# A change to a kernel

A Trainium2 kernel in raw Bass for eight cores. Each change is traced through the code before it is run; then its result is given, and at the end why.

## The inputs

From the reference program:

~~~python
D_MODEL = 1024
BATCH = 1
SEQ = 512
DEPTH = 1
CHUNK = 64
ATT_HEADS = 16
ATT_KV_HEADS = 2
ATT_HEAD_DIM = 64
ATT_GROUP = ATT_HEADS // ATT_KV_HEADS
WINDOW = 128
WINDOW_CHUNKS = WINDOW // CHUNK
ATT_Q_W = ATT_HEADS * ATT_HEAD_DIM
ATT_KV_W = ATT_KV_HEADS * ATT_HEAD_DIM
DN_HEADS = 8
DN_KEY_DIM = 128
DN_VAL_DIM = 128
DN_QK_W = DN_HEADS * DN_KEY_DIM
DN_V_W = DN_HEADS * DN_VAL_DIM
CONV_K = 4
CONV_W = 2 * DN_QK_W + DN_V_W
N_BRANCHES = 2
IN_SPLITS = (ATT_Q_W, ATT_KV_W, ATT_KV_W, CONV_W, DN_HEADS, DN_HEADS, DN_V_W, N_BRANCHES * D_MODEL)
IN_COLS = sum(IN_SPLITS)
D_FF = 4 * D_MODEL
EPS = 1e-6
NEG_BIG = -1e30
kernel_name = "hybrid_swa_sink_gated_deltanet_block"
_drawn_inputs = setup_inputs
def setup_inputs(seed: int = 0) -> dict:
    key = jax.random.key(seed)
    ks = jax.random.split(key, 16)
    f32 = jnp.float32
    def normal(k, shape, scale):
        return jax.random.normal(k, shape, f32) * scale
    x = normal(ks[0], (BATCH, SEQ, D_MODEL), 1.0)
    norm_mix_w = 1.0 + normal(ks[1], (DEPTH, D_MODEL), 0.02)
    w_in = normal(ks[2], (DEPTH, D_MODEL, IN_COLS), D_MODEL ** -0.5)
    b_gate = normal(ks[3], (DEPTH, N_BRANCHES * D_MODEL), 0.02)
    attn_sinks = normal(ks[4], (DEPTH, ATT_HEADS), 0.5)
    conv_w = normal(ks[5], (DEPTH, CONV_K, CONV_W), CONV_K ** -0.5)
    a_log = jnp.log(jax.random.uniform(ks[6], (DEPTH, DN_HEADS), f32, 1.0, 16.0))
    dt = jnp.exp(jax.random.uniform(ks[7], (DEPTH, DN_HEADS), f32, math.log(1e-3), math.log(1e-1)))
    dt_bias = dt + jnp.log(-jnp.expm1(-dt))
    dn_norm_w = 1.0 + normal(ks[8], (DEPTH, DN_VAL_DIM), 0.02)
    w_branch_attn = normal(ks[9], (DEPTH, ATT_Q_W, D_MODEL), ATT_Q_W ** -0.5)
    w_branch_delta = normal(ks[10], (DEPTH, DN_V_W, D_MODEL), DN_V_W ** -0.5)
    w_out = normal(ks[11], (DEPTH, D_MODEL, D_MODEL), D_MODEL ** -0.5)
    norm_mlp_w = 1.0 + normal(ks[12], (DEPTH, D_MODEL), 0.02)
    w_mlp_up = normal(ks[13], (DEPTH, D_MODEL, D_FF), D_MODEL ** -0.5)
    w_mlp_down = normal(ks[14], (DEPTH, D_FF, D_MODEL), 0.5 * D_FF ** -0.5)
    final_norm_w = 1.0 + normal(ks[15], (D_MODEL,), 0.02)
    return {"x": x, "norm_mix_w": norm_mix_w, "w_in": w_in, "b_gate": b_gate,
            "attn_sinks": attn_sinks, "conv_w": conv_w, "a_log": a_log, "dt_bias": dt_bias,
            "dn_norm_w": dn_norm_w, "w_branch_attn": w_branch_attn,
            "w_branch_delta": w_branch_delta, "w_out": w_out, "norm_mlp_w": norm_mlp_w,
            "w_mlp_up": w_mlp_up, "w_mlp_down": w_mlp_down, "final_norm_w": final_norm_w}
def setup_inputs(seed=0):
    import zlib
    import numpy as np
    out = dict(_drawn_inputs(seed))
    spreads = {}
    factors = {'norm_mix_w': 4.726,
     'b_gate': 8.0,
     'attn_sinks': 8.0,
     'dn_norm_w': 8.0,
     'norm_mlp_w': 18.808,
     'final_norm_w': 8.08}
    for name, (base, spread) in spreads.items():
        noise = np.random.default_rng([zlib.crc32(name.encode()), seed]).standard_normal(out[name].shape)
        drawn = base * np.exp(spread * noise) if base else spread * noise
        out[name] = __import__('jax').numpy.asarray(drawn.astype(out[name].dtype))
    for name, factor in factors.items():
        out[name] = (out[name] * factor).astype(out[name].dtype)
    return out
~~~

## The kernel

This version passes the check below. Parts that the changes do not touch are left out, as marked.

~~~python
import math
from contextlib import ExitStack
import concourse.bass as bass
from concourse import mybir
from concourse.alu_op_type import AluOpType as ALU
F32 = mybir.dt.float32
F32R = mybir.dt.float32r
ACT = mybir.ActivationFunctionType
AX_X = mybir.AxisListType.X
CORES = 8
P = 128
D = 1024
S = 512
KT = D // P
C = 64
HD = 64
NH = 8
NB = S // P
B32 = 32
FF = 4096
EPS = 1e-6
NEG = -1e30
LN_Q_SCALE = -0.5 * math.log(128)
COL_Q, COL_K, COL_V, COL_CONV = 0, 1024, 1152, 1280
COL_BETA = COL_CONV + 3 * D
COL_DZ = COL_BETA + 2 * NH
COL_GATE = COL_DZ + D
CONSTS = {}
N_CONST = 0
# ... lines 30 to 33 left out
PAR = {}
# ... lines 35 to 38 left out
N_PAR = _at
SLOTS = {}
# ... lines 41 to 45 left out
N_SLOTS = _at
ACC_BANK = {"kv": 3, "aq": 3, "dq": 6, "dq_b": 7, "ga": 3, "gd": 5, "dz": 4, "bra": 0, "brd": 1, "out": 0, "up0": 1,
            "up1": 0, "up2": 1, "up3": 0, "down": 1}
ACCS = list(ACC_BANK)
N_ACC_ACT = ACCS.index("bra")
def done(acc):
    acc = acc.removesuffix("_b")
    return SLOTS[acc] + (16 if acc == "down" else 1 if acc == "kv" else 4)
RING_0 = 6
X_BACK = 20
GROW = [(11, (("late_ring", 0), ("raw", 0))),
        (29, (("arg", 0), ("vtmp", 0))),
        (31, (("dinv", 0),)),
        (34, (("x", 0), ("v", 0), ("tt", 0))),
        (37, (("x", 2 * D), ("v", 2 * D), ("k", 2 * D), ("tt", 2 * D)))]
ADDED = [place for _, places in GROW for place in places]
RING_SIZE = RING_0 + len(ADDED)
SLOT = 2 * D
N_SMALL = 640
N_KV = 16
RK = 2
MAP = {}
_at = 0
for _n, _w in (("x", KT * S), ("k", NH * S), ("v", NB * NH * P), ("raw", RK * D), ("vtmp", 2 * S),
               ("own", KT * P), ("sub", 3 * D), ("arg", 2 * D), ("qt", NH * C), ("att", 2 * S + P),
               ("zaq", S), ("dz", S), ("ga", S), ("gd", S), ("x1", S), ("yt", S),
               ("const", N_CONST), ("par", N_PAR), ("wbd", KT * B32), ("small", N_SMALL), ("ring", RING_0 * SLOT)):
    MAP[_n] = _at
    _at += _w
ARENA = _at
EARLY = 2 * KT * S + 2 * RK * D + 2 * P
LATE = {}
# ... lines 78 to 83 left out
LATE_N = _at
def build(nc, x_t, x_own, w_kv, w_bd, w_own, params, row_params, consts, scr_l, scr_x, out):
    with ExitStack() as ctx:
        def sem(name):
            return ctx.enter_context(nc.semaphore(name))
        arena = ctx.enter_context(nc.sbuf_tensor("arena", [P, ARENA], F32))
        with ExitStack() as early:
            h_hi = early.enter_context(nc.sbuf_tensor("h_hi", [P, KT, S], F32R))
            h_lo = early.enter_context(nc.sbuf_tensor("h_lo", [P, KT, S], F32R))
            w_hi = early.enter_context(nc.sbuf_tensor("w_hi", [P, RK, D], F32R))
            w_lo = early.enter_context(nc.sbuf_tensor("w_lo", [P, RK, D], F32R))
            ident_r = early.enter_context(nc.sbuf_tensor("ident_r", [P, P], F32R))
            mask_r = early.enter_context(nc.sbuf_tensor("mask_r", [P, P], F32R))
        late = ctx.enter_context(nc.sbuf_tensor("late", [P, LATE_N], F32))
        ps = ctx.enter_context(nc.psum_tensor("ps", [P, 8, 512], F32))
        def flat(name, n, off=0):
            return arena[:, MAP[name] + off:MAP[name] + off + n]
        def grid(name, a, b, off=0):
            return flat(name, a * b, off).rearrange("p (a b) -> p a b", a=a)
        def lflat(name, n, off=0):
            return late[:, LATE[name] + off:LATE[name] + off + n]
        def heads(bank, n=NH):
            return ps[:, bank:bank + 2, :].rearrange("p b (h n) -> p (b h) n", n=P)
        xt = grid("x", KT, S)
        lmat = flat("x", NB * NH * P).rearrange("p (t h n) -> p t h n", t=NB, h=NH)
        tailk = lmat
        kT = grid("k", NH, S)
        vt = flat("v", NB * NH * P).rearrange("p (t h n) -> p t h n", t=NB, h=NH)
        dinv = lflat("dinv", NB * NH * C).rearrange("p (t h n) -> p t h n", t=NB, h=NH)
        raw = grid("raw", RK, D)
        vtmp = grid("vtmp", 2, S)
        l_blk, x_blk, t_blk = (flat("sub", D, D * i).rearrange("p (i j) -> p i j", i=B32) for i in range(3))
        ST, R, VN = (grid("sub", NH, P, D * i) for i in range(3))
        own = grid("own", KT, P)
        arg = [grid("arg", NH, P, D * i) for i in range(2)]
        zq = lflat("zq", D)
        qT = grid("qt", NH, C)
        at = lflat("at", S).rearrange("p (h n) -> p h n", h=NH)
        zaq, dz, ga, gd, x1, yt = (flat(n, S) for n in ("zaq", "dz", "ga", "gd", "x1", "yt"))
        cst = {n: flat("const", w, o) for n, (o, w) in CONSTS.items()}
        par = {n: flat("par", w, o) for n, (o, w) in PAR.items()}
        conv_w = par["conv"].rearrange("p (b t) -> p b t", t=4)
        wbd = grid("wbd", KT, B32)
        rstd_b = flat("x1", S)
        conv_in = flat("yt", S)
        xsq = grid("v", KT, S)
        tt = lflat("tt", NB * NH * P).rearrange("p (t h n) -> p t h n", t=NB, h=NH)
        bias_a, bias_d, fnw = (lflat("bias", S, S * i) for i in range(3))
        k_dup = flat("att", 256)
        v_tok = flat("att", P, 256)
        k_t2 = flat("att", 256, 384)
        q_s = flat("att", S, 640)
        z_tmp = lflat("z", D)
        a_t = flat("k", 4 * S).rearrange("p (j c a n) -> p j c a n", j=4, c=4, a=2)
        pr = grid("arg", NH, P)
        pt = grid("arg", NH, P, D)
        at_small = [0]
        def small(n):
            at_small[0] += n
            assert at_small[0] <= N_SMALL
            return flat("small", n, at_small[0] - n)
        ones, eps_c, lnq_c, lnq2_c, zero_c = small(P), small(1), small(1), small(1), small(1)
        sp_y, sp_t = small(64), small(64)
        sp_y3, sp_t3 = (a.rearrange("p (t n) -> p t n", t=NB) for a in (sp_y, sp_t))
        beta, g, G, gb = small(32), small(32), small(32), small(32)
        ss, lnss, acol, bcol, tcol, glast = (small(32) for _ in range(6))
        ealog = small(8)
        mx, es, den = small(8), small(8), small(8)
        ego, lnq, a2, oss, lms = small(4), small(4), small(4), small(4), small(4)
        ssx, rsx = small(2), small(2)
        def ring_size(s):
            return RING_0 + sum(len(places) for first, places in GROW if first <= s)
        def ring_place(s):
            if s < RING_0:
                return s
            for first, places in GROW:
                if first <= s < first + len(places):
                    return ring_size(first - 1) + s - first
            return ring_place(s - ring_size(s))
        def ring_uses(s):
            return sum(ring_place(r) == ring_place(s) for r in range(s + 1))
        def ring(s):
            if ring_place(s) < RING_0:
                return flat("ring", SLOT, SLOT * ring_place(s))
            name, off = ADDED[ring_place(s) - RING_0]
            return (flat if name in MAP else lflat)(name, SLOT, off)
        def cols(a, n, w=P):
            return a.unsqueeze(2).to_broadcast([P, n, w])
        def mat(name, n=NH, w=P):
            return cst[name][:, 0:w].unsqueeze(1).to_broadcast([P, n, w])
        bd_rows = flat("vtmp", S, S)
        x_in = [sem(f"x_in{i}") for i in range(4)]
        par_in, const_in, rows_in, out_sent = map(
            sem, ["par_in", "const_in", "rows_in", "out_sent"])
        raw_in = [sem(f"raw_in{i}") for i in range(RK)]
        own_in = [sem(f"own_in{i}") for i in range(RING_SIZE)]
        l_out, l_in, xb_out, inv_in = map(sem, ["l_out", "l_in", "xb_out", "inv_in"])
        (init_ok, xsq_a, xsq_v, ss_mm, lnx_ok, rstd_ok, wbd_ok, hhi_ok, hlo_ok, own_ok, cr_ok, bd_mm, bd_ok, bdt_mm,
         sp_dve, sp_act, g_ok, gc_mm, gc_ok, gexp_ok) = map(sem, [
             "init_ok", "xsq_a", "xsq_v", "ss_mm", "lnx_ok", "rstd_ok", "wbd_ok", "hhi_ok", "hlo_ok", "own_ok", "cr_ok",
             "bd_mm", "bd_ok", "bdt_mm", "sp_dve", "sp_act", "g_ok", "gc_mm", "gc_ok", "gexp_ok"])
        whi_ok, w_ok, kv_mm, normed, tap, conv_ok, silu_ok, vtr_mm, vt_ok = map(
            sem, ["whi_ok", "w_ok", "kv_mm", "normed", "tap", "conv_ok", "silu_ok", "vtr_mm", "vt_ok"])
        (gram_mm, dg_ok, ssk_ok, lnss_ok, ab_ok, row_mm, e_ok, l_ok, xz_ok, sub_a, sub_b, xt_ok,
         tt0_ok, d0_ok, z_mm, z_ok, uw_mm, uw_ok, z6_mm, z6_ok, u6_mm, u6_ok, ktr_mm, tk_ok, cexp_ok) = map(sem, [
             "gram_mm", "dg_ok", "ssk_ok", "lnss_ok", "ab_ok", "row_mm", "e_ok", "l_ok", "xz_ok",
             "sub_a", "sub_b", "xt_ok", "tt0_ok", "d0_ok", "z_mm", "z_ok", "uw_mm", "uw_ok", "z6_mm", "z6_ok", "u6_mm",
             "u6_ok", "ktr_mm", "tk_ok", "cexp_ok"])
        (own_mm, acc_a, acc_v, qtr_mm, qtap, qconv_ok, q_ok, qsq_ok, qss_mm, kq_mm, aarg_ok, ae_ok,
         at_ok, ks_mm, rt_ok, r_ok, vn_mm, vn_ok, su_mm, s_ok, o_mm, oe_ok, o_ok, osq_ok, oss_ok, oa_ok, oms_ok,
         olm_ok, ot_ok, of_ok, on_ok, y_ok, ytr_mm, yt_ok) = map(sem, [
             "own_mm", "acc_a", "acc_v", "qtr_mm", "qtap", "qconv_ok", "q_ok", "qsq_ok", "qss_mm", "kq_mm",
             "aarg_ok", "ae_ok", "at_ok", "ks_mm", "rt_ok", "r_ok", "vn_mm", "vn_ok", "su_mm", "s_ok",
             "o_mm", "oe_ok", "o_ok", "osq_ok", "oss_ok", "oa_ok", "oms_ok", "olm_ok", "ot_ok", "of_ok", "on_ok",
             "y_ok", "ytr_mm", "yt_ok"])
        (kat_mm, kat_ok, qat_mm, qat_ok, sc_mm, scm_ok, mx_ok, m_ok, pe_ok, esd_ok, exp_ok, es_ok, sum_ok, den_ok,
         rden_ok, pn_ok, pt_mm, pt_ok, pv_mm, ya_ok) = map(sem, [
             "kat_mm", "kat_ok", "qat_mm", "qat_ok", "sc_mm", "scm_ok", "mx_ok", "m_ok", "pe_ok", "esd_ok", "exp_ok",
             "es_ok", "sum_ok", "den_ok", "rden_ok", "pn_ok", "pt_mm", "pt_ok", "pv_mm", "ya_ok"])
        (gbias_ok, sig_ok, mg_ok, mgt_mm, mgt_ok, sx_ok, sx_mm, lx_ok, rx_ok, xnt_mm, xnt_ok, atr_mm, at2_ok, fin_ok) = map(sem, [
             "gbias_ok", "sig_ok", "mg_ok", "mgt_mm", "mgt_ok", "sx_ok", "sx_mm", "lx_ok", "rx_ok",
             "xnt_mm", "xnt_ok", "atr_mm", "at2_ok", "fin_ok"])
        block = ctx.enter_context(nc.Block())
        @block.sync
        def _(sp):
            def load_kv(b):
                if b >= RK:
                    sp.wait_ge(w_ok, b - RK + 1)
                sp.dma_start(raw[:, b % RK, :], w_kv[b]).then_inc(raw_in[b % RK], 16)
            def load_own(*slots):
                for s in slots:
                    grown = [n for n, (first, places) in enumerate(GROW) if first <= s < first + len(places)]
                    if grown == [0]:
                        sp.wait_ge(kv_mm, N_KV)
                    elif grown == [1]:
                        sp.wait_ge(own_mm, done("dz"))
# ... lines 220 to 231 left out
            def store_l(t):
                sp.wait_ge(l_ok, 2 * t + 2)
                for b in range(4):
                    rows = slice(B32 * b, B32 * b + B32)
                    sp.dma_start(scr_l[t].rearrange("h b i j -> b i h j")[b], lmat[rows, t, :, rows]).then_inc(l_out, 16)
            sp.dma_start(flat("par", N_PAR), params).then_inc(par_in, 16)
            for i in range(4):
                sp.dma_start(xt[:, 2 * i:2 * i + 2, :], x_t[:, 2 * i:2 * i + 2, :]).then_inc(x_in[i], 16)
                if i == 0:
                    load_kv(0)
            load_kv(1)
            sp.dma_start(flat("wbd", KT * B32), w_bd).then_inc(const_in, 16)
            sp.dma_start(flat("const", N_CONST), consts).then_inc(const_in, 16)
            load_own(0)
            for b in range(2, 11):
# ... lines 247 to 257 left out
            sp.wait_ge(l_out, 16 * 4 * NB)
            sp.dma_start(flat("sub", D), scr_l.rearrange("t h b i j -> (t h b) (i j)")).then_inc(l_in, 16)
            load_kv(15)
            load_own(*range(11, 16))
            sp.dma_start(lflat("bias", 3 * S), row_params).then_inc(rows_in, 16)
            load_own(*range(16, X_BACK))
            sp.wait_ge(conv_ok, N_KV)
            sp.dma_start(x1, x_own).then_inc(rows_in, 16)
            sp.wait_ge(sub_b, B32 - 1)
            sp.dma_start(scr_x[0].rearrange("t h b i j -> (t h b) (i j)"), flat("sub", D, D)).then_inc(xb_out, 16)
            sp.wait_ge(xt_ok, 1)
            sp.dma_start(scr_x[1].rearrange("t h b i j -> (t h b) (i j)"), flat("sub", D, 2 * D)).then_inc(xb_out, 16)
            sp.wait_ge(xb_out, 32)
            sp.wait_ge(d0_ok, 1)
# ... lines 272 to 284 left out
        def _(pool):
            pool.memset(flat("sub", D, D), 0.0).then_inc(xz_ok, 1)
            pool.wait_ge(xz_ok, 1)
            pool.memset(flat("sub", D, D)[:, 0:D:B32 + 1], 1.0).then_inc(xz_ok, 1)
            def lo(b):
                pool.wait_ge(whi_ok, b + 1)
                if b >= RK:
                    pool.wait_ge(kv_mm, b - RK + 1)
                pool.tensor_tensor(w_lo[:, b % RK, :], raw[:, b % RK, :], w_hi[:, b % RK, :].bitcast(F32),
                                   ALU.subtract).then_inc(w_ok, 1)
            lo(0)
            lo(1)
# ... lines 297 to 301 left out
            pool.wait_ge(own_ok, 1)
            pool.tensor_tensor(own, own, rstd_b[:, S - P:S].unsqueeze(1).to_broadcast([P, KT, P]), ALU.mult).then_inc(own_ok, 1)
            for b in range(2, N_KV):
                lo(b)
            pool.wait_ge(kv_mm, N_KV)
            pool.memset(lflat("tt", NB * NH * P), 0.0).then_inc(tt0_ok, 1)
            pool.memset(lflat("dinv", NB * NH * C), 0.0).then_inc(d0_ok, 1)
            pool.wait_ge(q_ok, 1)
            pool.tensor_tensor(zq[:, 0:S], flat("qt", S), flat("qt", S), ALU.mult).then_inc(qsq_ok, 1)
            pool.wait_ge(rows_in, 32)
            for n, (z, b) in enumerate(((ga, bias_a), (gd, bias_d))):
# ... lines 313 to 315 left out
        def _(pe):
            ident = cst["ident"]
            def products(out_ap, lhs, rhs, first, last):
                m = None
                for n, (a, b) in enumerate(((0, 0), (0, 1), (1, 0))):
                    m = pe.matmul(out_ap, lhs[a], rhs[b], start=first and n == 0, stop=last and n == 2)
                return m
            def kv_block(b, k_tiles=range(KT)):
                if k_tiles[0] == 0:
                    pe.wait_ge(w_ok, b + 1)
                    if b >= 2:
                        pe.wait_ge(conv_ok, b - 1)
                for k in k_tiles:
                    if b == 0:
                        pe.wait_ge(hlo_ok, k + 1)
                    w = [h[:, b % RK, P * k:P * k + P] for h in (w_hi, w_lo)]
                    m = products(ps[:, b % 2, :], w, (h_hi[:, k, :], h_lo[:, k, :]), k == 0, k == KT - 1)
                if k_tiles[-1] == KT - 1:
                    m.then_inc(kv_mm, 1)
            def acc_wait(name):
                for prev in reversed(ACCS[:ACCS.index(name)]):
                    if ACC_BANK[prev] == ACC_BANK[name]:
                        n = ACCS.index(prev)
                        pe.wait_ge(*((acc_a, n + 1) if n < N_ACC_ACT else (acc_v, n - N_ACC_ACT + 1)))
                        return
            def own_rows(k):
                return own[:, k, C:P]
            def folded_t(view):
                return lambda k: view.rearrange("p (c a n) -> p c a n", c=4, a=2)[:, k % 4, k // 4, :]
            def arrived(s):
                pe.wait_ge(own_in[ring_place(s)], 16 * ring_uses(s))
                return ring(s).rearrange("p (k n) -> p k n", k=2)
            def folded(name, lhs, n_slots=4, slot0=0, total=8):
                if slot0 == 0:
                    acc_wait(name)
                for i in range(slot0, slot0 + n_slots):
                    w = arrived(SLOTS[name] + i)
                    for kk in range(2):
                        k = 2 * i + kk
                        for half in range(2):
                            m = pe.matmul(ps[64 * half:64 * half + 64, ACC_BANK[name], :], lhs(k),
                                          w[:, kk, 512 * half:512 * half + 512], start=k == 0, stop=k == total - 1)
                    m.then_inc(own_mm, 1)
            def token_squares(k_tiles):
                m = None
                for k in k_tiles:
                    pe.wait_ge((xsq_a, xsq_v)[k % 2], k // 2 + 1)
                    m = pe.matmul(ps[:, 2, :], ones, xsq[:, k, :], start=k == 0, stop=k == KT - 1)
                return m
# ... lines 365 to 376 left out
            for t in range(NB):
                m = pe.matmul(ps[:, 7, 16 * t:16 * t + 16], bd_rows[:, P * t:P * t + P], cst["sum32"],
                              start=t == 0, stop=True, skip_group_check=True)
            m.then_inc(bdt_mm, 1)
            kv_block(2)
            pe.wait_ge(own_ok, 2)
# ... lines 383 to 407 left out
            def value_rows(v):
                pe.wait_ge(silu_ok, NH + v + 1)
                pe.wait_ge(*((vt_ok, v) if v else (qat_ok, 1)))
                for t in range(NB):
                    m = pe.transpose(ps[:, 2, P * t:P * t + P], vtmp[:, v % 2, P * t:P * t + P], ident)
                m.then_inc(vtr_mm, 1)
            pe.wait_ge(gc_ok, 4)
            pe.wait_ge(cr_ok, 2)
            for t in range(NB):
                tok = slice(P * t, P * t + P)
                pe.wait_ge(silu_ok, NH)
                for h in range(NH):
                    if t and h % 4 == 0:
                        pe.wait_ge(l_ok, 2 * t - 1 + h // 4)
                    m = pe.matmul(heads(4)[:, h, :], kT[:, h, tok], kT[:, h, tok], start=h % 4 == 0, stop=True,
                                  skip_group_check=True)
                m.then_inc(gram_mm, 1)
# ... lines 425 to 460 left out
            value_rows(7)
            pe.wait_ge(conv_ok, N_KV)
            pe.wait_ge(acc_a, ACCS.index("dq_b") + 1)
            for h in range(NH):
# ... lines 465 to 470 left out
            for h in range(NH):
                pe.matmul(ps[:, 6, C * h:C * h + C], kT[:, h, S - P:S], qT[:, h, :], start=h == 0, stop=True,
                          skip_group_check=True)
            for h in range(NH):
# ... lines 475 to 490 left out
            pe.wait_ge(pt_ok, 1)
            pe.wait_ge(vt_ok, NH)
            for hl in range(2):
                for half in range(2):
# ... lines 495 to 500 left out
            def z32(tp):
                if tp:
                    pe.wait_ge(z_ok, 2 * tp)
                for a in range(2):
                    up, dn = slice(64 * a, 64 * a + 32), slice(64 * a + 32, 64 * a + 64)
                    for i in range(16):
                        t, h = 2 * tp + i // 8, i % 8
                        m = pe.matmul(ps[up, 6 + a, 32 * i:32 * i + 32], lmat[dn, t, h, up], tt[dn, t, h, dn],
                                      start=i == 0, stop=True, skip_group_check=True)
                    m.then_inc(z_mm, 1)
# ... lines 511 to 527 left out
            def z64(t):
                pe.wait_ge(uw_ok, 8)
                if t >= 2:
                    pe.wait_ge(z6_ok, t - 1)
                for h in range(NH):
                    m = pe.matmul(ps[0:64, 6 + t % 2, C * h:C * h + C], lmat[C:P, t, h, 0:C], tt[C:P, t, h, C:P],
                                  start=h == 0, stop=True, skip_group_check=True)
                m.then_inc(z6_mm, 1)
            def u64(t):
                pe.wait_ge(z6_ok, t + 1)
                if t >= 2:
                    pe.wait_ge(u6_ok, t - 1)
                zv = z_tmp.rearrange("p (q h n) -> p q h n", q=2, h=NH)[0:C, t % 2, :, :]
                for h in range(NH):
                    m = pe.matmul(ps[0:64, 2 + t % 2, C * h:C * h + C], dinv[0:C, t, h, :], zv[:, h, :],
                                  start=h == 0, stop=True, skip_group_check=True)
                m.then_inc(u6_mm, 1)
# ... lines 545 to 551 left out
            z32(1)
            folded("bra", folded_t(yt), 1, 0)
            uw32(1)
            folded("bra", folded_t(yt), 1, 1)
            pe.wait_ge(acc_a, ACCS.index("dz") + 1)
            def key_rows(t):
                if t:
                    pe.wait_ge(tk_ok, t)
                for h in range(NH):
                    m = pe.transpose(heads(4)[:, h, :], kT[:, h, P * t:P * t + P], ident)
                m.then_inc(ktr_mm, 1)
            z64(0)
# ... lines 564 to 569 left out
            def scan(t):
                if t:
                    for g_, hs in enumerate(halves):
                        pe.wait_ge(s_ok, 2 * (t - 1) + g_ + 1)
                        for h in hs:
                            m = pe.matmul(heads(4)[:, h, :], kT[:, h, P * t:P * t + P], ST[:, h, :], start=h % 4 == 0,
                                          stop=True, skip_group_check=True)
                        m.then_inc(ks_mm, 1)
                for g_, hs in enumerate(halves):
                    if t:
                        pe.wait_ge(r_ok, 2 * (t - 1) + g_ + 1)
                        pe.wait_ge(s_ok, 2 * (t - 1) + g_ + 1)
                    else:
                        pe.wait_ge(tk_ok, 3)
                    for h in hs:
                        m = pe.matmul(heads(6)[:, h, :], tt[:, t, h, :], (R[:, h, :] if t else vt[:, 0, h, :]),
                                      start=h % 4 == 0, stop=True, skip_group_check=True)
                    m.then_inc(vn_mm, 1)
# ... lines 588 to 607 left out
            m.then_inc(o_mm, 1)
            folded("bra", folded_t(yt), 1, 2)
            folded("bra", folded_t(yt), 1, 3)
            pe.wait_ge(y_ok, 1)
            for c in range(4):
# ... lines 613 to 620 left out
            pe.wait_ge(mgt_ok, 1)
            folded("out", folded_t(yt))
            def row_sums(n):
                pe.wait_ge(sx_ok, n + 1)
                pe.matmul(ps[:, 4, n:n + 1], cst["fold"], ssx[:, n:n + 1], start=True, stop=True,
                          skip_group_check=True).then_inc(sx_mm, 1)
# ... lines 627 to 631 left out
            def mlp_rows(j):
                pe.wait_ge(acc_v, 4 + j)
                if j >= 2:
                    pe.wait_ge(at2_ok, j - 1)
                for c in range(4):
                    m = pe.transpose(ps[:, 2 + j % 2, P * c:P * c + P], (zq[:, 0:S], zq[:, S:D])[j % 2][:, P * c:P * c + P],
                                     ident)
                m.then_inc(atr_mm, 1)
            for j in range(4):
                folded(f"up{j}", folded_t(dz))
                if j == 0:
                    row_sums(0)
                else:
                    mlp_rows(j - 1)
            for j in range(4):
                if j == 1:
                    mlp_rows(3)
                if j == 0:
                    pe.wait_ge(at2_ok, 3)
                if j == 3:
                    pe.wait_ge(at2_ok, 4)
                folded("down", lambda k: a_t[:, k // 8, k % 4, (k // 4) % 2, :], 4, 4 * j, 32)
            row_sums(1)
        @block.scalar
        def _(act):
            def hi(b):
                act.wait_ge(raw_in[b % RK], 16 * (b // RK + 1))
                if b >= RK:
                    act.wait_ge(kv_mm, b - RK + 1)
                act.activation(w_hi[:, b % RK, :], raw[:, b % RK, :], ACT.Copy).then_inc(whi_ok, 1)
            def copy_acc(name, dst):
                act.wait_ge(own_mm, done(name))
                act.activation(dst, ps[:, ACC_BANK[name], :], ACT.Copy).then_inc(acc_a, 1)
            def silu(b):
                act.wait_ge(conv_ok, b + 1)
                v = kT[:, b, :] if b < NH else vtmp[:, b % 2, :]
                act.activation(v, v, ACT.Silu).then_inc(silu_ok, 1)
            act.preload_act_table_set("natural_log_exp_and_others")
            act.wait_ge(par_in, 16)
            for k in range(KT):
                act.wait_ge(x_in[k // 2], 16)
                act.activation(h_hi[:, k, :], xt[:, k, :], ACT.Identity, scale=par["mix"][:, k:k + 1]).then_inc(hhi_ok, 1)
                if k % 2 == 0:
                    act.activation(xsq[:, k, :], xt[:, k, :], ACT.Square).then_inc(xsq_a, 1)
                if k == 1:
                    hi(0)
            hi(1)
            act.wait_ge(init_ok, 1)
            act.wait_ge(ss_mm, 1)
            act.activation(rstd_b, ps[:, 2, :], ACT.Ln, bias=eps_c, scale=1.0 / D).then_inc(lnx_ok, 1)
            act.wait_ge(lnx_ok, 1)
            act.activation(rstd_b, rstd_b, ACT.Exp, scale=-0.5).then_inc(rstd_ok, 1)
            act.activation(ealog, par["alog"], ACT.Exp).then_inc(sp_act, 1)
            hi(2)
            silu(0)
            hi(3)
            silu(1)
            act.wait_ge(sp_dve, 3)
            act.activation(sp_t, sp_t, ACT.Exp).then_inc(sp_act, 1)
            act.wait_ge(sp_act, 2)
            act.activation(sp_t, sp_t, ACT.Ln, bias=1.0).then_inc(sp_act, 1)
            act.wait_ge(sp_dve, 4)
            act.activation(beta.rearrange("p (t n) -> p t n", t=NB), sp_y3[:, :, 0:NH], ACT.Exp,
                           scale=-1.0).then_inc(sp_act, 1)
            act.wait_ge(const_in, 32)
            act.activation(ident_r[:, :], cst["ident"], ACT.Copy).then_inc(cr_ok, 1)
            act.activation(mask_r[:, :], cst["mask_l"], ACT.Copy).then_inc(cr_ok, 1)
            hi(4)
            silu(2)
            act.wait_ge(own_mm, done("kv"))
            for dup in range(2):
                act.activation(k_dup.rearrange("p (j u n) -> p j u n", j=2, u=2)[:, :, dup, :],
                               ps[:, 3, 0:P].rearrange("p (j n) -> p j n", j=2), ACT.Copy).then_inc(kat_ok, 1)
            act.activation(v_tok, ps[:, 3, P:2 * P], ACT.Copy).then_inc(acc_a, 1)
            for b in range(3, 8):
                hi(b + RK)
                silu(b)
                if b == 6:
                    copy_acc("aq", zaq)
                    act.wait_ge(kat_mm, 1)
                    act.activation(k_t2, ps[:, 2, 0:256], ACT.Copy).then_inc(kat_ok, 1)
                    act.wait_ge(gc_ok, 1)
                    act.activation(tcol, ps[:, 6, 32:64], ACT.Copy).then_inc(gc_ok, 1)
                    act.wait_ge(gc_ok, 2)
                    act.activation(glast, ps[:, 6, 64:96], ACT.Exp).then_inc(gexp_ok, 1)
                    for half in range(2):
                        rows = slice(64 * half, 64 * half + 64)
                        act.activation(ego[rows], ps[rows, 6, 96 + 4 * half:100 + 4 * half], ACT.Exp).then_inc(gc_ok, 1)
            act.wait_ge(qat_mm, 1)
            act.activation(q_s.rearrange("p (a c n) -> p c a n", a=2, c=4),
                           ps[:, 2, :].rearrange("p (c a n) -> p c a n", c=4, a=2), ACT.Copy).then_inc(qat_ok, 1)
            for t in range(NB):
                hi(10 + t)
                act.wait_ge(ssk_ok, t + 1)
                act.activation(lnss[:, 8 * t:8 * t + 8], ss[:, 8 * t:8 * t + 8], ACT.Ln, bias=eps_c).then_inc(lnss_ok, 1)
                act.wait_ge(row_mm, t + 1)
                act.wait_ge(ab_ok, 2 * t + 2)
                for h in range(NH):
                    m = act.activation(arg[1][:, h, :], heads(6)[:, h, :], ACT.Exp, bias=acol[:, 8 * t + h:8 * t + h + 1])
                    if h % 4 == 3:
                        m.then_inc(e_ok, 1)
                silu(8 + t)
            silu(12)
            hi(14)
            hi(15)
            silu(13)
            silu(14)
            silu(15)
            act.wait_ge(pe_ok, 1)
            act.activation(pr, pr, ACT.Exp).then_inc(exp_ok, 1)
            act.wait_ge(esd_ok, 1)
            act.activation(es, es, ACT.Exp).then_inc(es_ok, 1)
            act.wait_ge(ab_ok, 2 * NB + 1)
            act.activation(acol, acol, ACT.Exp).then_inc(cexp_ok, 1)
            act.activation(tcol, tcol, ACT.Exp).then_inc(cexp_ok, 1)
            act.wait_ge(own_mm, done("dq"))
            for half in range(2):
                act.activation(zq[:, S * half:S * half + S], ps[:, 6 + half, :], ACT.Copy).then_inc(acc_a, 1)
            act.wait_ge(qconv_ok, 1)
            act.activation(flat("qt", S), flat("qt", S), ACT.Silu).then_inc(q_ok, 1)
            copy_acc("ga", ga)
            act.wait_ge(aarg_ok, 2)
            act.activation(lflat("at", S), lflat("at", S), ACT.Exp).then_inc(ae_ok, 1)
            act.wait_ge(qss_mm, 1)
            act.activation(lnq, ps[:, 3, 0:4], ACT.Ln, bias=eps_c).then_inc(oa_ok, 1)
            act.wait_ge(oa_ok, 1)
            act.activation(a2, lnq, ACT.Exp, scale=-1.0, bias=lnq2_c).then_inc(oa_ok, 1)
            act.wait_ge(pt_mm, 1)
            act.activation(pt, heads(0), ACT.Copy).then_inc(pt_ok, 1)
            act.wait_ge(pv_mm, 1)
            act.activation(yt.rearrange("p (c a n) -> p a c n", c=4, a=2),
                           ps[:, 2, :].rearrange("p (a c n) -> p a c n", a=2, c=4), ACT.Copy).then_inc(ya_ok, 1)
            copy_acc("gd", gd)
            act.wait_ge(own_mm, done("dz"))
# ... lines 766 to 770 left out
            for t in range(NB):
                for g_ in range(2):
                    hs = slice(4 * g_, 4 * g_ + 4)
                    act.wait_ge(vn_mm, 2 * t + g_ + 1)
                    if t:
                        act.wait_ge(su_mm, 2 * (t - 1) + g_ + 1)
                    act.activation(VN[:, hs, :], heads(6)[:, hs, :], ACT.Copy).then_inc(vn_ok, 1)
            act.wait_ge(oms_ok, 1)
            act.activation(lms, oss, ACT.Ln, scale=1.0 / 128, bias=eps_c).then_inc(olm_ok, 1)
            act.wait_ge(ot_ok, 1)
            act.activation(lms, lms, ACT.Exp, scale=-0.5, bias=lnq_c).then_inc(of_ok, 1)
            act.wait_ge(ytr_mm, 1)
            act.activation(zq[:, 0:S], ps[:, 2, :], ACT.Identity, scale=par["dnw"]).then_inc(yt_ok, 1)
            act.wait_ge(mgt_mm, 1)
            act.wait_ge(acc_v, 1)
            act.activation(yt, ps[:, 3, :], ACT.Copy).then_inc(mgt_ok, 1)
            def row_scale(n):
                act.wait_ge(acc_v, (3, 8)[n])
                act.activation(zaq, x1, ACT.Square, accum_out=ssx[:, n:n + 1]).then_inc(sx_ok, 1)
                act.wait_ge(sx_mm, n + 1)
                act.activation(rsx[:, n:n + 1], ps[:, 4, n:n + 1], ACT.Ln, bias=eps_c, scale=1.0 / D).then_inc(lx_ok, 1)
                act.wait_ge(lx_ok, n + 1)
                act.activation(rsx[:, n:n + 1], rsx[:, n:n + 1], ACT.Exp, scale=(-1.0, -0.5)[n]).then_inc(rx_ok, 1)
            row_scale(0)
            for j in range(4):
                act.wait_ge(atr_mm, j + 1)
                act.activation(a_t[:, j, :, :, :].rearrange("p c a n -> p (c a n)"), ps[:, 2 + j % 2, :],
                               ACT.Square).then_inc(at2_ok, 1)
            row_scale(1)
        @block.vector
        def _(dve):
            dve.memset(ones, 1.0)
            dve.memset(eps_c, EPS)
            dve.memset(lnq_c, LN_Q_SCALE)
            dve.memset(lnq2_c, 2 * LN_Q_SCALE)
            dve.memset(zero_c, 0.0).then_inc(init_ok, 1)
            dve.wait_ge(par_in, 16)
            for k in range(KT):
                dve.wait_ge(x_in[k // 2], 16)
                if k % 2:
                    dve.tensor_tensor(xsq[:, k, :], xt[:, k, :], xt[:, k, :], ALU.mult).then_inc(xsq_v, 1)
                dve.wait_ge(hhi_ok, k + 1)
                dve.scalar_tensor_tensor(out=h_lo[:, k, :], in0=xt[:, k, :], scalar=par["mix"][:, k:k + 1],
                                         in1=h_hi[:, k, :].bitcast(F32), op0=ALU.mult, op1=ALU.subtract).then_inc(hlo_ok, 1)
            def conv(b):
                v = kT[:, b, :] if b < NH else vtmp[:, b % 2, :]
                w = conv_w[:, NH + b, :]
                q = conv_in
                dve.wait_ge(kv_mm, b + 1)
                if b:
                    dve.wait_ge(conv_ok, b)
                dve.tensor_tensor(q, ps[:, b % 2, :], rstd_b, ALU.mult).then_inc(normed, 1)
                if b >= NH + 2:
                    dve.wait_ge(vtr_mm, b - NH - 1)
                if b == NH + 1:
                    dve.wait_ge(bdt_mm, 1)
                dve.wait_ge(normed, b + 1)
                dve.tensor_scalar(v, q, w[:, 3:4], None, ALU.mult).then_inc(tap, 1)
                for d in range(1, 4):
                    dve.wait_ge(tap, 3 * b + d)
                    m = dve.scalar_tensor_tensor(out=v[:, d:], in0=q[:, 0:S - d], scalar=w[:, 3 - d:4 - d], in1=v[:, d:],
                                                 op0=ALU.mult, op1=ALU.add)
                    m.then_inc(tap if d < 3 else conv_ok, 1)
            dve.wait_ge(rstd_ok, 1)
            dve.wait_ge(bd_mm, 1)
            dve.tensor_tensor(bd_rows, ps[:, 3, :], rstd_b, ALU.mult).then_inc(bd_ok, 1)
            conv(0)
            conv(1)
            bd = ps[:, 7, 0:64].rearrange("p (t n) -> p t n", t=NB)
            dve.wait_ge(bdt_mm, 1)
            dve.tensor_scalar(sp_y3[:, :, 0:NH], bd[:, :, 0:NH], -1.0, None, ALU.mult).then_inc(sp_dve, 1)
            dve.tensor_tensor(sp_y3[:, :, NH:16], bd[:, :, NH:16],
                              par["dtb"].unsqueeze(1).to_broadcast([P, NB, NH]), ALU.add).then_inc(sp_dve, 1)
            dve.wait_ge(sp_dve, 2)
            dve.scalar_tensor_tensor(out=sp_t, in0=sp_y, scalar=-1.0, in1=sp_y, op0=ALU.mult,
                                     op1=ALU.min).then_inc(sp_dve, 1)
            conv(2)
            dve.wait_ge(sp_act, 3)
            dve.scalar_tensor_tensor(out=sp_y, in0=sp_y, scalar=0.0, in1=sp_t, op0=ALU.max,
                                     op1=ALU.add).then_inc(sp_dve, 1)
            dve.wait_ge(sp_dve, 4)
            dve.scalar_tensor_tensor(out=g.rearrange("p (t n) -> p t n", t=NB), in0=sp_y3[:, :, NH:16], scalar=-1.0,
                                     in1=ealog.unsqueeze(1).to_broadcast([P, NB, NH]), op0=ALU.mult,
                                     op1=ALU.mult).then_inc(g_ok, 1)
            for b in range(3, 6):
                conv(b)
# ... lines 857 to 863 left out
            def value_out(v):
                dve.wait_ge(vtr_mm, v + 1)
                dve.tensor_tensor(vt[:, :, v, :], ps[:, 2, :].rearrange("p (t n) -> p t n", t=NB),
                                  cols(beta.rearrange("p (t n) -> p t n", t=NB)[:, :, v], NB), ALU.mult).then_inc(vt_ok, 1)
            dve.wait_ge(const_in, 32)
            dve.wait_ge(sp_act, 4)
# ... lines 870 to 906 left out
            def substitute(j):
                n = B32 - 1 - j
                t_now = t_blk[:, 0:n, 0:j + 1]
                if j:
                    dve.wait_ge(sub_b, j)
                dve.tensor_tensor(t_now, l_blk[:, j + 1:, j:j + 1].to_broadcast([P, n, j + 1]),
                                  x_blk[:, j:j + 1, 0:j + 1].to_broadcast([P, n, j + 1]), ALU.mult).then_inc(sub_a, 1)
                dve.wait_ge(sub_a, j + 1)
                dve.tensor_tensor(x_blk[:, j + 1:, 0:j + 1], x_blk[:, j + 1:, 0:j + 1], t_now,
                                  ALU.subtract).then_inc(sub_b, 1)
# ... lines 917 to 934 left out
            dve.wait_ge(qtr_mm, 1)
            qw = conv_w[:, 0:NH, :]
            q_tmp = lflat("z", S).rearrange("p (h n) -> p h n", h=NH)
            dve.tensor_tensor(qT, heads(0)[:, :, C:P], cols(qw[:, :, 3], NH, C), ALU.mult).then_inc(qtap, 1)
            for d in range(1, 4):
# ... lines 940 to 943 left out
                dve.wait_ge(qtap, 2 * d)
                dve.tensor_tensor(qT, qT, q_tmp, ALU.add).then_inc(qtap if d < 3 else qconv_ok, 1)
            dve.wait_ge(exp_ok, 1)
            dve.tensor_reduce(den, pr, AX_X, ALU.add).then_inc(sum_ok, 1)
# ... lines 948 to 961 left out
            def negated(dst, src, done):
                dve.tensor_scalar(dst, src, -1.0, None, ALU.mult).then_inc(done, 1)
            def level32(tp):
                zv = z_tmp.rearrange("p (q i n) -> p q i n", q=2, i=16)[:, tp, :, :]
# ... lines 966 to 980 left out
            def z6_copy(t):
                dve.wait_ge(z6_mm, t + 1)
                if t >= 2:
                    dve.wait_ge(u6_mm, t - 1)
                dve.tensor_copy(z6[0:C, t % 2], ps[0:64, 6 + t % 2, :].rearrange("p (h n) -> p h n", h=NH)).then_inc(z6_ok, 1)
            def level64(t):
                dve.wait_ge(u6_mm, t + 1)
                negated(tt[0:C, t, :, C:P], ps[0:64, 2 + t % 2, :].rearrange("p (h n) -> p h n", h=NH), u6_ok)
# ... lines 989 to 997 left out
            for t in range(NB):
# ... lines 999 to 1006 left out
                if t < NB - 1:
                    for g_ in range(2):
                        hs = slice(4 * g_, 4 * g_ + 4)
                        dve.wait_ge(su_mm, 2 * t + g_ + 1)
                        if t == 0:
                            dve.tensor_copy(ST[:, hs, :], heads(6)[:, hs, :]).then_inc(s_ok, 1)
                        else:
                            for h in range(4 * g_, 4 * g_ + 4):
                                m = dve.scalar_tensor_tensor(out=ST[:, h, :], in0=ST[:, h, :],
                                                             scalar=glast[:, 8 * t + h:8 * t + h + 1],
                                                             in1=heads(6)[:, h, :], op0=ALU.mult, op1=ALU.add)
                            m.then_inc(s_ok, 1)
            o4 = flat("zaq", S).rearrange("p (c n) -> p c n", c=4)
            dve.wait_ge(o_mm, 1)
            dve.tensor_tensor(o4, ps[:, 4, :].rearrange("p (c n) -> p c n", c=4), cols(ego, 4), ALU.mult).then_inc(oe_ok, 1)
# ... lines 1022 to 1054 left out
            for j in range(4):
                dve.wait_ge(own_mm, done(f"up{j}"))
                if j >= 2:
                    dve.wait_ge(atr_mm, j - 1)
                dve.tensor_scalar((zq[:, 0:S], zq[:, S:D])[j % 2], ps[:, ACC_BANK[f"up{j}"], :], 0.0, None, ALU.max).then_inc(acc_v, 1)
            dve.wait_ge(own_mm, done("down"))
            dve.wait_ge(rx_ok, 1)
# ... lines 1062 to 1067 left out
def shape_constants(np, core):
    i, j = np.arange(P)[:, None], np.arange(P)[None, :]
    mats = {"ident": i == j, "tri": i <= j, "later": i > j, "mask_l": np.where(i > j, 0.0, NEG),
            "mask_a": np.where(i <= j + C, 0.0, NEG), "tri_own": i <= j % C + C, "fold": i % C == j % C, "sum32": i % B32 == j,
            "key_mask": np.where((core == 0) & (j < C) & (i >= 0), NEG, 0.0)}
    return np.ascontiguousarray(np.concatenate([np.asarray(mats[n], np.float32)[:, 0:w] for n, (_, w) in CONSTS.items()], axis=1))
def kernel(x, norm_mix_w, w_in, b_gate, attn_sinks, conv_w, a_log, dt_bias, dn_norm_w, w_branch_attn, w_branch_delta,
# ... lines 1075 to 1079 left out
    def slots(m):
        m = np.asarray(m)
        return m.reshape(m.shape[0] // 256, 2, P, D).transpose(0, 2, 1, 3).reshape(-1, P, SLOT)
# ... lines 1083 to 1094 left out
    w_own = np.concatenate([mats[n] for n in SLOTS], axis=0)
    p, a = np.arange(P)[:, None], np.arange(8)[None, :]
    sink_head = 8 * (a // 2 % 2) + 2 * (2 * (a % 2) + p // C) + a // 4
    rows = {"mix": np.asarray(norm_mix_w)[0].reshape(KT, P).T, "mlp": np.asarray(norm_mlp_w)[0].reshape(KT, P).T,
            "conv": np.asarray(conv_w)[0].reshape(4, 24, P).transpose(2, 1, 0).reshape(P, 96),
            "alog": np.broadcast_to(np.asarray(a_log), (P, NH)), "dtb": np.broadcast_to(np.asarray(dt_bias), (P, NH)),
            "sinks": np.asarray(attn_sinks)[0][sink_head], "dnw": np.asarray(dn_norm_w)[0][:, None]}
    params = np.ascontiguousarray(np.concatenate([rows[n] for n in PAR], axis=1))
    def fold_row(v):
        return np.repeat(np.asarray(v).reshape(2, S), C, axis=0)
# ... lines 1105 to 1117 left out
    args = [nc.dram_tensor(n, v.shape, mybir.dt.from_np(v.dtype), kind="ExternalInput").ap() for n, v in in_maps[0].items()]
    args.append(nc.dram_tensor("scr_l", (NB, NH, 4, B32, B32), F32, kind="Internal").ap())
    args.append(nc.dram_tensor("scr_x", (2, NB, NH, 4, B32, B32), F32, kind="Internal").ap())
    args.append(nc.dram_tensor("y", (P, S), F32, kind="ExternalOutput").ap())
    build(nc, *args)
    res = run_bass_kernel_spmd(nc, in_maps, core_ids=list(range(CORES)))
    chunks = [np.asarray(r["y"]).reshape(2, C, S).transpose(1, 0, 2).reshape(C, D) for r in res.results]
    return np.concatenate(chunks, axis=0)[None]
~~~

## The check

Each version is built for the chip and then run in the instruction-level simulator with its race detector on. The run must end, and the outputs must be finite and agree with the reference within bounds. A version can fail by a data race, a semaphore race, a deadlock, NaN or inf, wrong values, a read of memory that it has not written, or a refusal by the build. The simulator fills memory that was never written with NaN and refuses most reads of bytes that still belong to an earlier tile. The race detector takes semaphore waits and drains, with what follows from them, as order. Queue order serves between TensorE's matmuls and transposes, except in the row-tile case below; on another engine it does not order a compute instruction's write after an earlier compute instruction's read, whatever the distance. It also counts as data races, when nothing orders them, two engines on one PSUM bank and 32-partition quadrant, reads included; two matmuls from different row tiles of one tiling mode into one bank and quadrant; and two Pool instructions in which different Q7 cores both read or both write the same 16 partitions, the cores being counted from each operand's start partition. A wait on an engine's compute instruction covers its earlier compute instructions. Most reads of SBUF or PSUM bytes last written under another tensor's name are refused, padding included.

## Change 1, to the kernel above

~~~diff
--- before.py
+++ after.py
@@ -125,7 +125,6 @@
         conv_w = par["conv"].rearrange("p (b t) -> p b t", t=4)
         wbd = grid("wbd", KT, B32)
         rstd_b = flat("x1", S)
-        conv_in = flat("yt", S)
         xsq = grid("v", KT, S)
         tt = lflat("tt", NB * NH * P).rearrange("p (t h n) -> p t h n", t=NB, h=NH)
         bias_a, bias_d, fnw = (lflat("bias", S, S * i) for i in range(3))
@@ -182,8 +181,8 @@
          sp_dve, sp_act, g_ok, gc_mm, gc_ok, gexp_ok) = map(sem, [
              "init_ok", "xsq_a", "xsq_v", "ss_mm", "lnx_ok", "rstd_ok", "wbd_ok", "hhi_ok", "hlo_ok", "own_ok", "cr_ok",
              "bd_mm", "bd_ok", "bdt_mm", "sp_dve", "sp_act", "g_ok", "gc_mm", "gc_ok", "gexp_ok"])
-        whi_ok, w_ok, kv_mm, normed, tap, conv_ok, silu_ok, vtr_mm, vt_ok = map(
-            sem, ["whi_ok", "w_ok", "kv_mm", "normed", "tap", "conv_ok", "silu_ok", "vtr_mm", "vt_ok"])
+        whi_ok, w_ok, kv_mm, normed, tap0_ok, tap, conv_ok, silu_ok, vtr_mm, vt_ok = map(
+            sem, ["whi_ok", "w_ok", "kv_mm", "normed", "tap0_ok", "tap", "conv_ok", "silu_ok", "vtr_mm", "vt_ok"])
         (gram_mm, dg_ok, ssk_ok, lnss_ok, ab_ok, row_mm, e_ok, l_ok, xz_ok, sub_a, sub_b, xt_ok,
          tt0_ok, d0_ok, z_mm, z_ok, uw_mm, uw_ok, z6_mm, z6_ok, u6_mm, u6_ok, ktr_mm, tk_ok, cexp_ok) = map(sem, [
              "gram_mm", "dg_ok", "ssk_ok", "lnss_ok", "ab_ok", "row_mm", "e_ok", "l_ok", "xz_ok",
@@ -662,6 +661,14 @@
             def copy_acc(name, dst):
                 act.wait_ge(own_mm, done(name))
                 act.activation(dst, ps[:, ACC_BANK[name], :], ACT.Copy).then_inc(acc_a, 1)
+            def tap0(b):
+                v = kT[:, b, :] if b < NH else vtmp[:, b % 2, :]
+                act.wait_ge(normed, b + 1)
+                if b >= NH + 2:
+                    act.wait_ge(vtr_mm, b - NH - 1)
+                if b == NH + 1:
+                    act.wait_ge(bdt_mm, 1)
+                act.activation(v, ps[:, b % 2, :], ACT.Copy, scale=conv_w[:, NH + b, 3:4]).then_inc(tap0_ok, 1)
             def silu(b):
                 act.wait_ge(conv_ok, b + 1)
                 v = kT[:, b, :] if b < NH else vtmp[:, b % 2, :]
@@ -682,8 +689,10 @@
             act.wait_ge(lnx_ok, 1)
             act.activation(rstd_b, rstd_b, ACT.Exp, scale=-0.5).then_inc(rstd_ok, 1)
             act.activation(ealog, par["alog"], ACT.Exp).then_inc(sp_act, 1)
+            tap0(0)
             hi(2)
             silu(0)
+            tap0(1)
             hi(3)
             silu(1)
             act.wait_ge(sp_dve, 3)
@@ -696,6 +705,7 @@
             act.wait_ge(const_in, 32)
             act.activation(ident_r[:, :], cst["ident"], ACT.Copy).then_inc(cr_ok, 1)
             act.activation(mask_r[:, :], cst["mask_l"], ACT.Copy).then_inc(cr_ok, 1)
+            tap0(2)
             hi(4)
             silu(2)
             act.wait_ge(own_mm, done("kv"))
@@ -704,6 +714,7 @@
                                ps[:, 3, 0:P].rearrange("p (j n) -> p j n", j=2), ACT.Copy).then_inc(kat_ok, 1)
             act.activation(v_tok, ps[:, 3, P:2 * P], ACT.Copy).then_inc(acc_a, 1)
             for b in range(3, 8):
+                tap0(b)
                 hi(b + RK)
                 silu(b)
                 if b == 6:
@@ -724,6 +735,7 @@
                 hi(10 + t)
                 act.wait_ge(ssk_ok, t + 1)
                 act.activation(lnss[:, 8 * t:8 * t + 8], ss[:, 8 * t:8 * t + 8], ACT.Ln, bias=eps_c).then_inc(lnss_ok, 1)
+                tap0(8 + t)
                 act.wait_ge(row_mm, t + 1)
                 act.wait_ge(ab_ok, 2 * t + 2)
                 for h in range(NH):
@@ -731,11 +743,15 @@
                     if h % 4 == 3:
                         m.then_inc(e_ok, 1)
                 silu(8 + t)
+            tap0(12)
+            hi(14)
             silu(12)
-            hi(14)
+            tap0(13)
             hi(15)
             silu(13)
+            tap0(14)
             silu(14)
+            tap0(15)
             silu(15)
             act.wait_ge(pe_ok, 1)
             act.activation(pr, pr, ACT.Exp).then_inc(exp_ok, 1)
@@ -815,19 +831,13 @@
             def conv(b):
                 v = kT[:, b, :] if b < NH else vtmp[:, b % 2, :]
                 w = conv_w[:, NH + b, :]
-                q = conv_in
+                q = ps[:, b % 2, :]
                 dve.wait_ge(kv_mm, b + 1)
-                if b:
-                    dve.wait_ge(conv_ok, b)
-                dve.tensor_tensor(q, ps[:, b % 2, :], rstd_b, ALU.mult).then_inc(normed, 1)
-                if b >= NH + 2:
-                    dve.wait_ge(vtr_mm, b - NH - 1)
-                if b == NH + 1:
-                    dve.wait_ge(bdt_mm, 1)
-                dve.wait_ge(normed, b + 1)
-                dve.tensor_scalar(v, q, w[:, 3:4], None, ALU.mult).then_inc(tap, 1)
+                dve.tensor_tensor(q, q, rstd_b, ALU.mult).then_inc(normed, 1)
+                dve.wait_ge(tap0_ok, b + 1)
                 for d in range(1, 4):
-                    dve.wait_ge(tap, 3 * b + d)
+                    if d > 1:
+                        dve.wait_ge(tap, 2 * b + d - 1)
                     m = dve.scalar_tensor_tensor(out=v[:, d:], in0=q[:, 0:S - d], scalar=w[:, 3 - d:4 - d], in1=v[:, d:],
                                                  op0=ALU.mult, op1=ALU.add)
                     m.then_inc(tap if d < 3 else conv_ok, 1)
~~~

### Trace

**Step 1. The hunks in order.**
- View hunk: `conv_in` (512 columns of `yt`) goes.
- Semaphore hunk: `tap0_ok` is added to both the name tuple and the string list (10 names, 10 strings).
- ACT helper: `tap0(b)` waits on `normed`, sometimes `vtr_mm` or `bdt_mm`. It reads PSUM bank b % 2 and writes `kT[:, b, :]` or `vtmp[:, b % 2, :]`.
- ACT calls: `tap0(0)` before `hi(2)`, `tap0(1)` before `hi(3)`, `tap0(2)` after the `mask_r` copy, `tap0(3..7)` at the top of the loop, `tap0(8 + t)` after the `lnss` activation, and `tap0(12..15)` around `hi(14)`, `hi(15)` and the silus. `hi(14)` now precedes `silu(12)`.
- DVE `conv`: it normalises the bank in place, drops the `conv_ok`, `vtr_mm`, `bdt_mm` and own `normed` waits, adds `dve.wait_ge(tap0_ok, b + 1)`, and renumbers `tap` waits to 2 * b + d - 1.

**Step 2. Operands of the new instructions.** In `dve.tensor_tensor(q, q, rstd_b, ALU.mult)` the operand `q` is `[128, 512]` fp32 in PSUM and `rstd_b` is in SBUF. The PSUM page of the Trainium skill allows a VectorE instruction one tensor input from PSUM and 4-byte writes there, so this is legal. The taps take `in0=q[:, 0:S - d]` from PSUM and `in1=v[:, d:]` from SBUF, again one PSUM input. `tap0` reads a PSUM bank with a `[P, 1]` fp32 scale at columns 4 * (8 + b) + 3, at most 95 of 96. Those bytes come from `params`, and ACT has waited `par_in` 16.

**Step 3. Bank b % 2 over time.** Could the three engines meet on it? For b = 0, PE signals `kv_mm` 1, DVE writes bank 0 and signals `normed` 1, and ACT waits `normed` 1, reads, and signals `tap0_ok` 1. DVE then waits `tap0_ok` 1 and reads. PE returns to bank 0 in `kv_block(2)` behind `pe.wait_ge(conv_ok, b - 1)`, that is `conv_ok` 1. That covers the DVE reads and, through `tap0_ok`, the ACT read. For b = 15 the bank is 1, and the printed later wait `pe.wait_ge(conv_ok, N_KV)` stands before later work. These handoffs are ordered.

**Step 4. The `tap` count.** Each conv now increments `tap` twice. For b = 0, d = 2 waits 1 and d = 3 waits 2. For b = 7 the waits are 15 and 16 with 14 carried in, and for b = 15 they are 31 and 32. Each matches the increment of the tap just before. The d = 1 tap is ordered by `tap0_ok`, which also carries `normed` since ACT waited for it.

**Step 5. Removed waits.** `conv_ok` b protected the single `conv_in` buffer from the next normalisation; the buffer is gone, and bank alternation under PE's wait replaces it. The `vtmp` guards moved with the write. For b = 10, `tap0` waits `vtr_mm` 1, so the transposes of value block 0 have left slot 0. For b = 9 it waits `bdt_mm` 1 for `bd_rows`. Both precede the activation.

**Step 6. Progress for b = 0 and 1.** ACT has issued `hi(0)` and `hi(1)`, signalled `rstd_ok`, and then stops in `tap0(0)` for `normed` 1. DVE needs `kv_mm` 1 and `bd_mm` 1; the lines producing `bd_mm` are left out. The old ACT order already held `hi(2)` behind `kv_mm` 1. `tap0(0)` fills `tap0_ok` 1, conv(0) ends, and `silu(0)` passes. `tap0(1)` needs `normed` 2, hence `kv_mm` 2, which rests on `w_ok` 2 from `hi(1)` and `lo(1)`, both ahead of it. No cycle appears in the printed lines for these two.

**Step 7. Progress for b = 2.** Does anything between `silu(1)` and `tap0(2)` need conv(2)? The ACT order is:
- `act.wait_ge(sp_dve, 3)`, Exp, `act.wait_ge(sp_act, 2)`, Ln giving `sp_act` 3,
- `act.wait_ge(sp_dve, 4)`, the `beta` activation,
- `act.wait_ge(const_in, 32)`, two copies, then `tap0(2)`.

The DVE order after `conv(1)` is:
- a multiply giving `sp_dve` 1, an add giving 2, the `ALU.min` instruction giving 3,
- `conv(2)`,
- `dve.wait_ge(sp_act, 3)`, then the `out=sp_y` instruction whose `.then_inc(sp_dve, 1)` gives 4.

Inside `conv(2)` DVE signals `normed` 3 and then executes `dve.wait_ge(tap0_ok, 3)`. Only `tap0(2)` makes `tap0_ok` 3; calls 0 and 1 leave it at 2. ACT is stopped at `act.wait_ge(sp_dve, 4)` with `sp_dve` at 3, ahead of `tap0(2)`. DVE cannot reach the fourth increment before `conv(2)` finishes.

**Step 8. Can another path open that cycle?** The printed `sp_dve` increments are exactly the four DVE ones, three before `conv(2)` and one after. Both waits sit in program order on their queues, so neither engine can pass its wait. In the old kernel conv(2) needed nothing from ACT at this place: its tap 3 was the DVE `tensor_scalar`, and the needed `hi(2)` lay earlier. The new `tap0_ok` edge closes the cycle. It depends on no timing.

**Step 9. The remaining call sites.** For b = 3 to 7 `tap0(b)` precedes `hi(b + RK)` and needs `kv_mm` b + 1, whose `hi(b)` was issued two trips earlier, so that order is consistent. For b = 8 to 11 the place relative to `ssk_ok`, `ab_ok` and the convs depends on DVE lines left out. In the tail, `tap0(12)` needs `hi(12)`, issued at t = 2, and `hi(14)` needs `kv_mm` 13, which conv(12) also needs. None of these is reached.

**Step 10. Weighing.** The bank handoffs, operand rules and tap counts hold in the printed lines, so no race is expected ahead of the stall. The cycle of step 7 is certain on every schedule: ACT waits for `sp_dve` 4, DVE waits for `tap0_ok` 3, and the other engines then run dry. The forecast is a deadlock during the third convolution block.

Verdict before the run: it deadlocks (chance of passing: 2 in 100).

### Result

The version deadlocked.

~~~text
DeadlockException: Deadlock detected!
simulate(): machine quiescent with 21 timeline(s) still parked — deadlock:
  core 0 I-1871: parked on SemWait { wait: SyncWait { sync_type: semaphore, id: 146, ant_name: Some("sp_dve"), wait_mode: sem_ge_imm, wait_value: Some(4), wait_reg: None }, receive_overhead_ns: 8 }
  core 0 I-2185: parked on SemWait { wait: SyncWait { sync_type: semaphore, id: 156, ant_name: Some("tap0_ok"), wait_mode: sem_ge_imm, wait_value: Some(3), wait_reg: None }, receive_overhead_ns: 7 }
[cut]
~~~

## Trying a fix

Step 7 found this cycle: ACT is parked on sp_dve 4 ahead of `tap0(2)`, DVE on tap0_ok 3 inside `conv(2)`. A repair must issue `tap0(2)` before the sp_dve 4 wait; after the Ln, sp_act 3 is signalled too. The printed message is cut after these two timelines.

~~~diff
--- before.py
+++ after.py
@@ -700,4 +700,5 @@
             act.wait_ge(sp_act, 2)
             act.activation(sp_t, sp_t, ACT.Ln, bias=1.0).then_inc(sp_act, 1)
+            tap0(2)
             act.wait_ge(sp_dve, 4)
             act.activation(beta.rearrange("p (t n) -> p t n", t=NB), sp_y3[:, :, 0:NH], ACT.Exp,
@@ -706,5 +707,4 @@
             act.activation(ident_r[:, :], cst["ident"], ACT.Copy).then_inc(cr_ok, 1)
             act.activation(mask_r[:, :], cst["mask_l"], ACT.Copy).then_inc(cr_ok, 1)
-            tap0(2)
             hi(4)
             silu(2)
~~~

`tap0(2)` then needs only normed 3, whose kv_mm 3 rests on `hi(2)` and conv_ok 1, all earlier. DVE finishes `conv(2)`, finds sp_act 3 and signals sp_dve 4. No count or space changes. The risk is a second cycle: `tap0(7)` stands behind the gc_ok 1 wait, and `tap0(8 + t)` between lnss_ok and e_ok, against DVE lines left out. Their order likely suits these places, so a pass is favoured. Chance of passing: 74 in 100.

The patched version passed the check.

The run confirms that the cycle is gone and that no later call site blocks or races in the simulator; the patched version was not run on a chip. The patch cures the fault and adds no wait. The `beta` activation and the two copies already stood behind `conv(2)`, since sp_dve 4 always followed it. The try's "must" is too strong: by the printed waits, moving VectorE's `dve.wait_ge(sp_act, 3)` and the `out=sp_y` instruction behind it ahead of `conv(2)` would break this cycle as well (not run). The forecast's doubt about `tap0(7)` and `tap0(8 + t)` was a guess at left-out lines, and the run clears it there. No other printed place needs mending.

## Why change 1 failed

The deciding rule comes from the code and the message: each engine runs its own waits in program order, and a count that only a later instruction of a blocked queue can raise never comes. The PSUM page of the Trainium skill states that ScalarE and VectorE queues are strict FIFO. Before the change `conv(2)` took its first tap from VectorE itself and asked nothing of ScalarE beyond work it had already issued. A chip would hang too, by the same cycle (not run).

The trace in hindsight. The forecast was right. Step 7 decided it and step 8, which tested for another path and found none, holds. One detail of step 9 is wrong: `hi(b)` is issued two trips earlier only for b = 5 to 7, while `hi(3)` and `hi(4)` are issued before the loop; they still precede `tap0(3)` and `tap0(4)`, so its conclusion stands. Recounted: two `tap` increments per block give waits 15 and 16 for b = 7, and 31 and 32 for b = 15; `sp_dve` has four printed increments. Step 6 rested on left-out lines for `bd_mm`, and step 9 for blocks 8 to 11. The failing run says nothing on blocks after 2; the patched version, which keeps those placements, settles both doubts for the simulator.

To carry over. When part of a block's work moves to another engine and adds a wait back, check at each call site that no wait ahead of the new instruction needs an increment that the other engine makes only after that block.
